# A change to a kernel

A Trainium2 kernel in Tile for eight cores. Each change is traced through the code before it is run; then its result is given, and at the end why.

## The inputs

From the reference program:

~~~python
D_MODEL = 1024
BATCH = 1
SEQ = 512
DEPTH = 1
MEM_LEN = 256
MOBA_HEADS = 8
MOBA_HEAD_DIM = 64
MOBA_BLOCK = 256
MOBA_TOPK = 3
FOX_HEADS = 8
FOX_HEAD_DIM = 64
MEM_HEADS = 4
MEM_HEAD_DIM = 128
Q_BLOCK = 128
ROPE_THETA = 500000.0
ROPE_FRACTION_DIV = 4
N_BRANCHES = 3
D_FF = ((-((-8 * D_MODEL) // 3)) + 255) // 256 * 256
NORM_EPS = 1e-6
MOBA_WIDTH = MOBA_HEADS * MOBA_HEAD_DIM
FOX_WIDTH = FOX_HEADS * FOX_HEAD_DIM
MEM_WIDTH = MEM_HEADS * MEM_HEAD_DIM
IN_SIZES = (MOBA_WIDTH,) * 3 + (FOX_WIDTH,) * 3 + (FOX_HEADS, MEM_WIDTH) + (D_MODEL,) * N_BRANCHES
D_IN = sum(IN_SIZES)
kernel_name = "hybrid_moba_fox_memory_layer"
_drawn_inputs = setup_float32
def setup_float32(seed: int = 0) -> dict:
    key = jax.random.key(0)
    ks = jax.random.split(key, 24)
    L = DEPTH
    def normal(k, shape, scale):
        return jax.random.normal(k, shape, jnp.float32) * scale
    def gain(k, shape):
        return 1.0 + 0.1 * jax.random.normal(k, shape, jnp.float32)
    return {
        "x": normal(ks[0], (BATCH, SEQ, D_MODEL), 1.0),
        "mem": normal(ks[1], (BATCH, MEM_LEN, D_MODEL), 1.0),
        "g_mix": gain(ks[2], (L, D_MODEL)),
        "w_in": normal(ks[3], (L, D_MODEL, D_IN), D_MODEL ** -0.5),
        "b_forget": 4.0 + 0.5 * jax.random.normal(ks[4], (L, FOX_HEADS), jnp.float32),
        "g_q_moba": gain(ks[5], (L, MOBA_HEAD_DIM)),
        "g_k_moba": gain(ks[6], (L, MOBA_HEAD_DIM)),
        "g_q_fox": gain(ks[7], (L, FOX_HEAD_DIM)),
        "g_k_fox": gain(ks[8], (L, FOX_HEAD_DIM)),
        "g_q_mem": gain(ks[9], (L, MEM_HEAD_DIM)),
        "g_k_mem": gain(ks[10], (L, MEM_HEAD_DIM)),
        "g_mem": gain(ks[11], (L, D_MODEL)),
        "w_mem_kv": normal(ks[12], (L, D_MODEL, 2 * MEM_WIDTH), D_MODEL ** -0.5),
        "w_br_moba": normal(ks[13], (L, MOBA_WIDTH, D_MODEL), MOBA_WIDTH ** -0.5),
        "w_br_fox": normal(ks[14], (L, FOX_WIDTH, D_MODEL), FOX_WIDTH ** -0.5),
        "w_br_mem": normal(ks[15], (L, MEM_WIDTH, D_MODEL), MEM_WIDTH ** -0.5),
        "w_out": normal(ks[16], (L, D_MODEL, D_MODEL), D_MODEL ** -0.5),
        "g_ffn": gain(ks[17], (L, D_MODEL)),
        "w_gate": normal(ks[18], (L, D_MODEL, D_FF), D_MODEL ** -0.5),
        "w_up": normal(ks[19], (L, D_MODEL, D_FF), D_MODEL ** -0.5),
        "w_down": normal(ks[20], (L, D_FF, D_MODEL), D_FF ** -0.5),
    }
def setup_float32(seed=0):
    import zlib
    import numpy as np
    out = dict(_drawn_inputs(seed))
    spreads = {}
    factors = {'g_q_moba': 5.983,
     'g_k_moba': 5.891,
     'g_q_fox': 4.584,
     'g_k_fox': 4.977,
     'g_q_mem': 8.0,
     'g_k_mem': 8.0,
     'g_mem': 6.234}
    for name, (base, spread) in spreads.items():
        noise = np.random.default_rng([zlib.crc32(name.encode()), seed]).standard_normal(out[name].shape)
        drawn = base * np.exp(spread * noise) if base else spread * noise
        out[name] = jnp.asarray(drawn.astype(out[name].dtype))
    for name, factor in factors.items():
        out[name] = (out[name] * factor).astype(out[name].dtype)
    return out
def setup_inputs():
    return {k: jnp.asarray(v).astype(jnp.bfloat16) for k, v in setup_float32(0).items()}
~~~

## The kernel

This version passes the check below.

~~~python
from contextlib import ExitStack
import ml_dtypes
import numpy as np
from concourse import mybir, bass
bf = mybir.dt.bfloat16
f32 = mybir.dt.float32
AF = mybir.ActivationFunctionType
OP = mybir.AluOpType
AX = mybir.AxisListType
G = [list(range(8))]
ALL = ("core_a", "core_b", "hbm")
EPS = 1e-6
def input_shard_spec():
    return {
        "w_br_moba": (None, None, ALL),
        "w_br_fox": (None, None, ALL),
        "w_br_mem": (None, None, ALL),
        "w_out": (None, None, ALL),
        "w_gate": (None, None, ALL),
        "w_up": (None, None, ALL),
        "w_down": (None, ALL, None),
    }
def kernel(tc, ins, outs):
    _body(tc, ins, outs)
def _body(tc, ins, outs):
    nc = tc.nc
    V, S, P, T = nc.vector, nc.scalar, nc.gpsimd, nc.tensor
    x, mem, w = ins["x"], ins["mem"], ins["w_in"]
    out = outs[0]
    S.preload_act_table_set("natural_log_exp_and_others")
    def after(a, *bs):
        for b in bs:
            tc.add_manual_dep(a.ins, b.ins.name, mybir.DependencyInfo(mybir.DependencyClass.NoSync, mybir.DependencyReason.DATA),
                              reason="engine order")
    ii = np.arange(128)
    cb = np.zeros((128, 5, 128), np.float32)
    cb[:, 0] = np.eye(128)
    cb[:, 1] = (ii[:, None] <= ii[None, :]) * -1.0
    cb[:, 2] = -1.0
    cb[:, 3] = (ii[None, :] > ii[:, None]) * -1e30
    cb[:, 4] = 2 * np.eye(128)
    inv = 1.0 / (500000.0 ** (np.arange(8) * 2.0 / 16))
    ang = (np.arange(512)[:, None] * inv[None, :])
    cf = np.zeros((128, 2, 4, 16), np.float32)
    for t in range(4):
        a = ang[t * 128:(t + 1) * 128]
        cf[:, 0, t] = np.concatenate([np.cos(a), np.cos(a)], 1)
        cf[:, 1, t] = np.concatenate([np.sin(a), -np.sin(a)], 1)
    cbd = nc.inline_tensor(cb.reshape(128, 640).astype(ml_dtypes.bfloat16))
    cfd = nc.inline_tensor(cf.reshape(128, 128))
    es = ExitStack()
    sb = es.enter_context(tc.sbuf_pool(name="sb", bufs=1))
    wk = es.enter_context(tc.sbuf_pool(name="wk", bufs=2))
    w1 = es.enter_context(tc.sbuf_pool(name="w1", bufs=1))
    banks = [es.enter_context(tc.psum_pool(name=f"bank{i}", bufs=1)) for i in range(8)]
    def bank(i, shape, dt=f32):
        return banks[i].tile(shape, dt, name=f"b{i}", tag="b")
    yall = [sb.tile([128, 8, 256], bf, name=f"yall{c}") for c in range(2)]
    ycall = sb.tile([128, 8, 256], bf, name="ycall")
    mall = [sb.tile([128, 8, 128], bf, name=f"ma{c}") for c in range(4)]
    x2all = [sb.tile([128, 8, 128], bf, name=f"xa{c}") for c in range(4)]
    drs = [sb.tile([128, 8, 128], bf, name=f"dr{rt}") for rt in range(4)]
    fas = [sb.tile([128, 8, 128], bf, name=f"fa{rt}") for rt in range(4)]
    every = [*yall, ycall, *mall, *x2all, *drs, *fas]
    cc = es.enter_context(tc.collective(replica_groups=G, shared_outs=[e[:] for e in every], sems=len(every)))
    left = list(cc.sems)
    def bcast(dst, src, pat, kind="repeat"):
        r = left.pop(0)
        inc = cc.remote_dma_broadcast_einops(dst, src, remote_sem=r, **{kind: pat})
        cc.wait_inc(r, inc, acquire=[dst])
    idt = sb.tile([128, 128], bf, name="idt")
    S.dma_start(out=idt[:], in_=cbd[:, 0:128])
    cbt = sb.tile([128, 4, 128], bf, name="cbt")
    idb, tri, triones, msk, id2 = idt[:], cbt[:, 0, :], cbt[:, 0:2, :], cbt[:, 2, :], cbt[:, 3, :]
    m1 = cbt[:, 1, :]
    xs = [sb.tile([128, 1024], bf, name=f"xs{t}") for t in range(4)]
    ms = [sb.tile([128, 1024], bf, name=f"ms{t}") for t in range(2)]
    wq = [sb.tile([128, 8, 194 - 2 * b], bf, name=f"wq{b}") for b in range(2)]
    V.memset(wq[0][:, :, 193:194], 0.0)
    wmk = sb.tile([128, 8, 128], bf, name="wmk")
    wmv = sb.tile([128, 8, 128], bf, name="wmv")
    wc = sb.tile([128, 8, 128], bf, name="wc")
    def cols(src, o, n):
        return src[0, :, bass.ds(o, n)].rearrange("(k p) c -> p k c", p=128)
    def load_x(t):
        nc.sync.dma_start(out=xs[t][:], in_=x[0, 128 * t:128 * t + 128, :])
    def load_m(t):
        nc.sync.dma_start(out=ms[t][:], in_=mem[0, 128 * t:128 * t + 128, :])
    load_x(0)
    load_x(1)
    pid = nc.sync.partition_id()
    pidv = nc.vector.partition_id()
    h2 = pid // 2
    for b in range(2):
        for j in range(3):
            nc.sync.dma_start(out=wq[1 - b][:, :, j * 64:j * 64 + 64],
                              in_=cols(w, pid * 64 + (b * 3 + j) * 512, 64))
        if b == 0:
            nc.sync.dma_start(out=wq[0][:, :, 192:193], in_=cols(w, pid + 3072, 1))
    bfo = sb.tile([128, 1], bf, name="bfo")
    nc.sync.dma_start(out=bfo[:], in_=ins["b_forget"][0:1, bass.ds(pid, 1)].to_broadcast([128, 1]))
    load_x(2)
    cft = sb.tile([128, 2, 4, 16], f32, name="cft")
    nc.sync.dma_start(out=cft[:].rearrange("p a b c -> p (a b c)"), in_=cfd[:, :])
    grope = sb.tile([128, 2, 16], bf, name="grope")
    nc.sync.dma_start(out=grope[:, 0, :], in_=ins["g_q_moba"][0:1, 0:16].to_broadcast([128, 16]))
    nc.sync.dma_start(out=grope[:, 1, :], in_=ins["g_k_moba"][0:1, 0:16].to_broadcast([128, 16]))
    nc.sync.dma_start(out=wmk[:], in_=cols(ins["w_mem_kv"], h2 * 128, 128))
    load_x(3)
    nc.sync.dma_start(out=wc[:], in_=cols(w, h2 * 128 + 3080, 128))
    nc.sync.dma_start(out=cbt[:].rearrange("p a b -> p (a b)"), in_=cbd[:, 128:640])
    load_m(0)
    load_m(1)
    gmemb = sb.tile([128, 2, 128], bf, name="gmemb")
    nc.sync.dma_start(out=gmemb[:, 0, :], in_=ins["g_q_mem"][0:1, :].to_broadcast([128, 128]))
    nc.sync.dma_start(out=gmemb[:, 1, :], in_=ins["g_k_mem"][0:1, :].to_broadcast([128, 128]))
    nc.sync.dma_start(out=wmv[:], in_=cols(ins["w_mem_kv"], h2 * 128 + 512, 128))
    grA = sb.tile([16, 128], bf, name="grA")
    S.dma_start(out=grA[0:8, :], in_=ins["g_mix"][0].rearrange("(k p) -> k p", p=128))
    S.dma_start(out=grA[8:16, :], in_=ins["g_mem"][0].rearrange("(k p) -> k p", p=128))
    grB = sb.tile([10, 128], bf, name="grB")
    P.dma_start(out=grB[0:1, 64:128], in_=ins["g_q_moba"][0:1, :])
    P.dma_start(out=grB[0:1, 0:64], in_=ins["g_q_fox"][0:1, :])
    P.dma_start(out=grB[1:2, 64:128], in_=ins["g_k_moba"][0:1, :])
    P.dma_start(out=grB[1:2, 0:64], in_=ins["g_k_fox"][0:1, :])
    P.dma_start(out=grB[2:10, :], in_=ins["g_ffn"][0].rearrange("(k p) -> k p", p=128))
    wg = sb.tile([128, 8, 384], bf, name="wg")
    for b in range(3):
        nc.sync.dma_start(out=wg[:, :, b * 128:b * 128 + 128],
                          in_=w[0, :, bass.ds(pid * 128 + 3592 + 1024 * b, 128)].rearrange("(k p) c -> p k c", p=128))
    wbr = sb.tile([128, 8, 128], bf, name="wbr")
    nc.sync.dma_start(out=wbr[64:128], in_=ins["w_br_moba"][0].rearrange("(r d) c -> d r c", d=64))
    nc.sync.dma_start(out=wbr[0:64], in_=ins["w_br_fox"][0].rearrange("(r d) c -> d r c", d=64))
    wbc = sb.tile([128, 4, 128], bf, name="wbc")
    nc.sync.dma_start(out=wbc[:], in_=ins["w_br_mem"][0].rearrange("(r d) c -> d r c", d=128))
    xo = sb.tile([128, 4, 128], bf, name="xo")
    nc.sync.dma_start(out=xo[:], in_=x[0, :, bass.ds(pid * 128, 128)].rearrange("(t p) c -> p t c", p=128))
    wo = sb.tile([128, 8, 128], bf, name="wo")
    nc.sync.dma_start(out=wo[:], in_=ins["w_out"][0].rearrange("(r d) c -> d r c", d=128))
    wgu = sb.tile([128, 2, 8, 352], bf, name="wgu")
    nc.sync.dma_start(out=wgu[:, 0], in_=ins["w_gate"][0].rearrange("(k p) c -> p k c", p=128))
    nc.sync.dma_start(out=wgu[:, 1], in_=ins["w_up"][0].rearrange("(k p) c -> p k c", p=128))
    wdn = sb.tile([128, 3, 1024], bf, name="wdn")
    nc.sync.dma_start(out=wdn[:, 0:2, :], in_=ins["w_down"][0, 0:256, :].rearrange("(k p) c -> p k c", p=128))
    nc.sync.dma_start(out=wdn[0:96, 2, :], in_=ins["w_down"][0, 256:352, :])
    with tc.manual_schedule():
        wz = sb.tile([128, 512], bf, name="wz")
        V.memset(wz[:], 0.0)
        ones = sb.tile([128, 1], bf, name="ones")
        V.memset(ones[:], 1.0)
        sel = sb.tile([33, 128], bf, name="sel")
        V.memset(sel[:], 0.0)
        V.memset(sel[0:1, :], 1.0)
        V.memset(sel[32:33, :], 1.0)
        cka = sb.tile([33, 512], bf, name="cka")
        V.memset(cka[:], 0.0)
        halfp = sb.tile([128, 1], f32, name="halfp")
        V.memset(halfp[:], -0.5)
        epst = sb.tile([128, 1], f32, name="epst")
        V.memset(epst[:], EPS)
        one1 = sb.tile([128, 1], f32, name="one1")
        V.memset(one1[:], 1.0)
        def warm(n):
            d = bank(7, [128, 512])
            for _ in range(n):
                T.matmul(d[:], lhsT=wz[:, 0:128], rhs=wz[:], start=True, stop=True)
        warm(9)
        gT = sb.tile([128, 26], f32, name="gT")
        gps = bank(6, [128, 16], bf)
        T.transpose(gps[:], grA[:], idb[0:16, 0:16])
        V.tensor_copy(gT[:, 0:16], gps[:])
        gqk = sb.tile([128, 128], f32, name="gqk")
        ropeC = sb.tile([128, 4, 2, 16], f32, name="ropeC")
        ropeS = sb.tile([128, 4, 2, 16], f32, name="ropeS")
        gqc = sb.tile([128, 1], f32, name="gqc")
        gkc = sb.tile([128, 1], f32, name="gkc")
        stat = sb.tile([128, 8, 3], f32, name="stat")
        xT = sb.tile([128, 4, 8, 128], bf, name="xT")
        mT = sb.tile([128, 2, 8, 128], bf, name="mT")
        def stats(i, src):
            sq = w1.tile([128, 1024], bf, name="sqj")
            S.activation(sq[:], src, AF.Square, accum_out=stat[:, i, 0:1])
        def rstat(i, n):
            V.tensor_scalar(stat[:, i:i + n, 2], stat[:, i:i + n, 0], EPS / 1024, EPS * EPS, OP.mult, OP.add)
            S.activation(stat[:, i:i + n, 1], stat[:, i:i + n, 0], AF.Ln, bias=epst[:], scale=1.0 / 1024)
            S.activation(stat[:, i:i + n, 1], stat[:, i:i + n, 1], AF.Exp, scale=-0.5)
        tps = {}
        fillers = []
        def gap():
            if fillers:
                fillers.pop(0)()
        def transp(key, src, b):
            tps[key] = tp = bank(b, [128, 8, 128], bf)
            for k in range(8):
                T.transpose(tp[:, k, :], src[:, k * 128:k * 128 + 128], idb)
        qT = [sb.tile([128, 2, 128], bf, name=f"qT{t}") for t in range(2)]
        kT = sb.tile([128, 4, 128], bf, name="kT")
        vv = [sb.tile([128, 2, 64], bf, name=f"vv{t}") for t in range(4)]
        lfh = sb.tile([128, 4], bf, name="lfh")
        lfl = sb.tile([128, 4], bf, name="lfl")
        ymf = [sb.tile([128, 256], bf, name=f"ymf{c}") for c in range(2)]
        def heads(pj):
            return pj[:, 0:512].rearrange("p (b c) -> p b c", b=2)
        class Pair:
            def __init__(self, p):
                self.p = p
                self.pj = [None, None]
            def proj(self, i, b):
                if self.pj[i] is None:
                    self.pj[i] = bank(2 * self.p + i, [128, 512])
                n = 193 - b
                for k in range(8):
                    T.matmul(self.pj[i][:, 256 * b:256 * b + n], lhsT=xT[:, 2 * self.p + i, k, :], rhs=wq[b][:, k, 0:n],
                             start=(k == 0), stop=(k == 7))
            def norm_sq(self, i):
                if i == 0:
                    self.sq = w1.tile([128, 2, 4, 64], f32, name="sqq")
                S.activation(self.sq[:, i].rearrange("p (b s) d -> p b (s d)", b=2), heads(self.pj[i])[:, :, 0:128], AF.Square)
            def norm_ss(self):
                p, pj = self.p, self.pj
                ps = slice(2 * p, 2 * p + 2)
                ss = wk.tile([128, 2, 4], f32, name="ss")
                V.tensor_reduce(ss[:].rearrange("p t a -> p (t a)"), self.sq[:].rearrange("p t a d -> p (t a) d"), axis=AX.X, op=OP.add)
                gap()
                V.scalar_tensor_tensor(ss[:], ss[:], 1.0 / 64, stat[:, ps, 2].unsqueeze(2).to_broadcast([128, 2, 4]), OP.mult, OP.add)
                self.sc = wk.tile([128, 2, 4], f32, name="sc")
                S.activation(self.sc[:], ss[:], AF.Ln)
                S.activation(self.sc[:], self.sc[:], AF.Exp, scale=-0.5)
            def forget(self):
                p, pj = self.p, self.pj
                ps = slice(2 * p, 2 * p + 2)
                self.z = wk.tile([128, 2], f32, name="z")
                self.fa = wk.tile([128, 2], f32, name="fa")
                for i in range(2):
                    V.scalar_tensor_tensor(self.z[:, i:i + 1], pj[i][:, 192:193], stat[:, 2 * p + i, 1:2], bfo[:], OP.mult, OP.add)
                gap()
                V.scalar_tensor_tensor(self.fa[:], self.z[:], -1.0, self.z[:], OP.mult, OP.min)
                S.activation(self.fa[:], self.fa[:], AF.Exp)
                S.activation(self.fa[:], self.fa[:], AF.Ln, bias=one1[:])
            def scale(self):
                p, pj, sc = self.p, self.pj, self.sc
                self.qk = qk = wk.tile([128, 2, 2, 2, 64], bf, name="qk")
                for i in range(2):
                    V.tensor_tensor(qk[:, i].rearrange("p s b d -> p b s d"),
                                    heads(pj[i])[:, :, 0:128].rearrange("p b (s d) -> p b s d", s=2),
                                    sc[:, i].rearrange("p (b s) -> p b s", b=2).unsqueeze(3).to_broadcast([128, 2, 2, 64]), OP.mult)
                ra = w1.tile([128, 2, 2, 2, 16], f32, name="ra")
                xr = qk[:, :, :, 1, 0:16]
                gap()
                V.tensor_tensor(ra[:, 0], xr, ropeC[:, 2 * p:2 * p + 2], OP.mult)
                V.tensor_tensor(ra[:, 1], xr, ropeS[:, 2 * p:2 * p + 2], OP.mult)
                gap()
                V.tensor_tensor(qk[:, :, :, 1, 0:8], ra[:, 0, :, :, 0:8], ra[:, 1, :, :, 8:16], OP.add)
                V.tensor_tensor(qk[:, :, :, 1, 8:16], ra[:, 0, :, :, 8:16], ra[:, 1, :, :, 0:8], OP.add)
            def lf(self):
                p, fa, z = self.p, self.fa, self.z
                V.scalar_tensor_tensor(fa[:], z[:], 0.0, fa[:], OP.min, OP.subtract)
                gap()
                V.tensor_copy(lfh[:, 2 * p:2 * p + 2], fa[:])
                gap()
                V.tensor_tensor(lfl[:, 2 * p:2 * p + 2], fa[:], lfh[:, 2 * p:2 * p + 2], OP.subtract)
            def vals(self):
                for i in range(2):
                    S.activation(vv[2 * self.p + i][:], heads(self.pj[i])[:, :, 128:192], AF.Copy, scale=stat[:, 2 * self.p + i, 1:2])
            def turn(self, bk, bq):
                p, qk = self.p, self.qk
                tk, tq = bank(bk, [128, 2, 128], bf), bank(bq, [128, 2, 128], bf)
                for s, d in ((1, tk), (0, tq)):
                    for i in range(2):
                        T.transpose(d[:, i, :], qk[:, i, s].rearrange("p b d -> p (b d)"), idb)
                V.tensor_scalar(kT[:, 2 * p:2 * p + 2, :], tk[:], gkc[:], None, OP.mult)
                S.activation(qT[p][:], tq[:], AF.Copy, scale=gqc[:])
            def cums(self, b):
                p = self.p
                ck = bank(b, [33, 2, 128])
                n = 0
                for t_ in range(2 * p + 2):
                    for l in (lfh, lfl):
                        lhs = l[:, t_:t_ + 1].to_broadcast([128, 33])
                        if t_ < 2 * p:
                            T.matmul(ck[:], lhsT=lhs, rhs=m1.unsqueeze(1).to_broadcast([128, 2, 128]), start=(n == 0), stop=False)
                        elif t_ == 2 * p:
                            T.matmul(ck[:], lhsT=lhs, rhs=triones, start=(n == 0), stop=False)
                        else:
                            T.matmul(ck[:, 1, :], lhsT=lhs, rhs=tri, start=False, stop=(l is lfl))
                        n += 1
                self.ck = ck
            def cums_hi(self):
                p, ck = self.p, self.ck
                c0 = slice(256 * p, 256 * p + 256)
                self.ckf = ckf = ck[:].rearrange("p a b -> p (a b)")
                self.tb = tb = wk.tile([33, 256], bf, name="tb")
                S.copy(tb[32:33], ckf[32:33])
                S.copy(cka[0:1, c0], ckf[0:1])
            def cums_lo(self):
                c0 = slice(256 * self.p, 256 * self.p + 256)
                V.tensor_tensor(cka[32:33, c0], self.ckf[32:33], self.tb[32:33], OP.subtract)
        class Attn:
            def __init__(self, t, *bs):
                self.t, self.n, self.bs = t, 128 * (t + 1), bs
                self.nm = w1.tile([128, 2], f32, name=f"nm{t}")
                self.rs = w1.tile([128, 2], f32, name=f"rs{t}")
                self.pr = sb.tile([128, 2, 128 * (t + 1)], bf, name=f"pr{t}")
                self.s = [None, None]
            def scores(self):
                t, n = self.t, self.n
                self.s = [bank(b, [128, n])[:] for b in self.bs]
                for h in (1, 0):
                    T.matmul(self.s[h], lhsT=qT[t // 2][h * 64:h * 64 + 64, t % 2, :],
                             rhs=kT[h * 64:h * 64 + 64, 0:t + 1, :].rearrange("p a b -> p (a b)"), start=True, stop=False)
                for h in (1, 0):
                    T.matmul(self.s[h][:, n - 128:n], lhsT=idb, rhs=msk, start=False, stop=(h == 1))
                T.matmul(self.s[0], lhsT=sel[:], rhs=cka[:, 0:n], start=False, stop=True)
            def top(self, hs=(1, 0)):
                for h in hs:
                    V.tensor_reduce(self.nm[:, h:h + 1], self.s[h], axis=AX.X, op=OP.max, negate=True)
            def exp(self, hs=(1, 0)):
                for h in hs:
                    S.activation(self.pr[:, h, :], self.s[h], AF.Exp, bias=self.nm[:, h:h + 1], accum_out=self.rs[:, h:h + 1])
            def inv(self):
                self.ri = sb.tile([128, 2], f32, name=f"ri{self.t}")
                V.reciprocal(self.ri[:], self.rs[:])
            def diag(self, E):
                self.dg = sb.tile([128, 2, 128], bf, name=f"dg{self.t}")
                for h in (1, 0):
                    E.tensor_scalar(self.dg[:, h, :], idb, self.ri[:, h:h + 1], None, OP.mult)
            def turn(self, *bs):
                t = self.t
                self.pt = [None, None]
                if len(bs) == 1:
                    self.one = bank(bs[0], [128, 2, t + 1, 128])
                    self.pt = [self.one[:, 0], self.one[:, 1]]
                else:
                    self.one = None
                    self.pt = [bank(b, [128, t + 1, 128])[:] for b in bs]
                for h in (1, 0):
                    for j in range(t + 1):
                        T.matmul(self.pt[h][:, j, :], lhsT=self.pr[:, h, j * 128:j * 128 + 128], rhs=self.dg[:, h, :], start=True, stop=True)
            def evac(self, act=True):
                p = sb.tile([128, 2, self.t + 1, 128], bf, name=f"ptb{self.t}")
                self.pts = [p[:, 0], p[:, 1]]
                if self.one is not None:
                    (S.copy if act else V.tensor_copy)(p[:], self.one[:])
                else:
                    q = sb.tile([128, self.t + 1, 128], bf, name=f"pta{self.t}")
                    self.pts[1] = q[:]
                    (S.copy if act else V.tensor_copy)(q[:], self.pt[1])
                    S.copy(p[:, 0], self.pt[0])
            def pv(self, b):
                t = self.t
                self.y = y = bank(b, [128, 128])
                for h in (1, 0):
                    for j in range(t + 1):
                        T.matmul(y[h * 64:h * 64 + 64, :], lhsT=vv[j][:, h, :], rhs=self.pts[h][:, j], start=(j == 0), stop=(j == t))
            def done(self):
                t = self.t
                V.tensor_copy(ymf[t // 2][:, (t % 2) * 128:(t % 2) * 128 + 128], self.y[:])
        wkl = sb.tile([128, 8, 128], bf, name="wkl")
        wcl = sb.tile([128, 8, 128], bf, name="wcl")
        wkh = sb.tile([128, 8, 128], bf, name="wkh")
        wch = sb.tile([128, 8, 128], bf, name="wch")
        xhT = sb.tile([128, 2, 8, 128], bf, name="xhT")
        ftmp = [sb.tile([128, 8, 128], f32, name=f"ftmp{i}") for i in range(2)]
        def fold1(src, go, tmp):
            P.tensor_tensor(tmp[:], src[:], gT[:, go:go + 8].unsqueeze(2).to_broadcast([128, 8, 128]), OP.mult)
        def fold2(tmp, hi, lo):
            P.tensor_tensor(lo[:], tmp[:], hi[:], OP.subtract)
        def foldhi(src, go, hi, ks, act=False):
            for k in ks:
                if act:
                    S.activation(hi[:, k, :], src[:, k, :], AF.Copy, scale=gT[:, go + k:go + k + 1])
                else:
                    V.tensor_scalar(hi[:, k, :], src[:, k, :], gT[:, go + k:go + k + 1], None, OP.mult)
        hv = pidv % 2
        mv = sb.tile([128, 2, 128], bf, name="mv")
        yc = sb.tile([128, 256], bf, name="yc")
        class Mem:
            def __init__(self):
                self.pj, self.hi, self.lo, self.ss, self.sc, self.th, self.tl, self.t2, self.tt = [[None, None] for _ in range(9)]
                for g in range(2):
                    self.hi[g], self.lo[g] = [sb.tile([128, 2, 128], bf, name=f"hl{n}{g}") for n in "ab"]
            def proj(self, g, b):
                self.pj[g] = pj = bank(b, [128, 2, 128])
                src, hi, lo = ((mT, wkh, wkl), (xhT, wch, wcl))[g]
                for i in range(2):
                    for k in range(8):
                        T.matmul(pj[:, i, :], lhsT=src[:, i, k, :], rhs=hi[:, k, :], start=(k == 0), stop=False)
                        T.matmul(pj[:, i, :], lhsT=src[:, i, k, :], rhs=lo[:, k, :], start=False, stop=(k == 7))
            def projv(self, b):
                pv = bank(b, [128, 2, 128])
                for i in range(2):
                    for k in range(8):
                        T.matmul(pv[:, i, :], lhsT=mT[:, i, k, :], rhs=wmv[:, k, :], start=(k == 0), stop=(k == 7))
                self.pvv = pv
            def vals(self):
                for i in range(2):
                    S.activation(mv[:, i], self.pvv[:, i], AF.Copy, scale=stat[:, 4 + i, 1:2])
            def norm_sq(self, g):
                self.sq = w1.tile([128, 2, 128], f32, name=f"sqm{g}")
                S.activation(self.sq[:], self.pj[g][:], AF.Square)
            def norm_ss(self, g):
                ss = wk.tile([128, 2], f32, name=f"ssm{g}")
                V.tensor_reduce(ss[:], self.sq[:], axis=AX.X, op=OP.add)
                V.scalar_tensor_tensor(ss[:], ss[:], 1.0 / 128, stat[:, 4 + 2 * g:6 + 2 * g, 2], OP.mult, OP.add)
                self.sc[g] = sc = wk.tile([128, 2], f32, name=f"scm{g}")
                S.activation(sc[:], ss[:], AF.Ln)
                S.activation(sc[:], sc[:], AF.Exp, scale=-0.5)
            def kfin(self):
                kf = w1.tile([128, 2, 128], f32, name="kf")
                for i in range(2):
                    V.scalar_tensor_tensor(kf[:, i], self.pj[0][:, i], self.sc[0][:, i:i + 1], gqk[:], OP.mult, OP.mult)
                self.pj[0] = kf
            def high(self, g):
                S.copy(self.hi[g][:], self.pj[g][:])
            def low(self, g):
                V.tensor_tensor(self.lo[g][:], self.pj[g][:], self.hi[g][:], OP.subtract)
            def turn(self, g, b):
                self.tt[g] = bank(b, [128, 2, 2, 128], bf)
                for j, s_ in enumerate((self.hi[g], self.lo[g])):
                    for i in range(2):
                        T.transpose(self.tt[g][:, j, i, :], s_[:, i, :], idb)
            def evac(self, g):
                self.t2[g] = t2 = sb.tile([128, 2, 2, 128], bf, name=f"hlt{g}")
                V.tensor_copy(t2[:], self.tt[g][:])
                self.th[g], self.tl[g] = t2[:, 0], t2[:, 1]
            def scores(self, b):
                self.s = s = bank(b, [128, 2, 256])
                (kh, qh), (kl, ql) = self.th, self.tl
                for t in range(2):
                    for n, (q, k) in enumerate(((qh, kh), (qh, kl), (ql, kh))):
                        T.matmul(s[:, t, :], lhsT=q[:, t, :], rhs=k.rearrange("p a b -> p (a b)"), start=(n == 0), stop=(n == 2))
            def top(self):
                mx = w1.tile([128, 2], f32, name="mxm")
                V.tensor_reduce(mx[:], self.s[:], axis=AX.X, op=OP.max)
                self.nm = w1.tile([128, 2], f32, name="nmm")
                V.scalar_tensor_tensor(self.nm[:], mx[:], -1.0, self.sc[1][:], OP.mult, OP.mult)
            def exp(self):
                self.pr = w1.tile([128, 2, 256], bf, name="prm")
                self.rs = rs = w1.tile([128, 2], f32, name="rsm")
                for t in range(2):
                    S.activation(self.pr[:, t], self.s[:, t, :], AF.Exp, bias=self.nm[:, t:t + 1], scale=self.sc[1][:, t:t + 1],
                                 accum_out=rs[:, t:t + 1])
            def diag(self):
                ri = wk.tile([128, 2], f32, name="ri")
                V.reciprocal(ri[:], self.rs[:])
                gap()
                self.dg = w1.tile([128, 2, 128], bf, name="dgm")
                for t in range(2):
                    V.tensor_scalar(self.dg[:, t, :], idb, ri[:, t:t + 1], None, OP.mult)
            def pturn(self, b):
                self.pt = pt = bank(b, [128, 2, 256])
                for t in range(2):
                    for j in range(2):
                        T.matmul(pt[:, j, t * 128:t * 128 + 128], lhsT=self.pr[:, t, j * 128:j * 128 + 128], rhs=self.dg[:, t, :],
                                 start=True, stop=True)
            def pevac(self):
                self.pts = w1.tile([128, 2, 256], bf, name="ptsm")
                V.tensor_copy(self.pts[:], self.pt[:])
            def out(self, b):
                y = bank(b, [128, 256])
                for j in range(2):
                    T.matmul(y[:], lhsT=mv[:, j], rhs=self.pts[:, j, :], start=(j == 0), stop=(j == 1))
                V.tensor_copy(yc[:], y[:])
        rb = sb.tile([128, 4], bf, name="rb")
        rbc = sb.tile([128, 512], f32, name="rbc")
        th = [sb.tile([128, 3, 256], bf, name=f"th{c}") for c in range(2)]
        gas = {}
        def rows_r(b):
            rbp = bank(b, [128, 512])
            for t in range(4):
                T.matmul(rbp[:, t * 128:t * 128 + 128], lhsT=rb[:, t:t + 1].to_broadcast([128, 128]), rhs=idb, start=True, stop=True)
            S.copy(rbc[:], rbp[:])
        def fold_wg(b):
            P.tensor_tensor(wg[:, :, b * 128:b * 128 + 128], wg[:, :, b * 128:b * 128 + 128],
                            gT[:, 0:8].unsqueeze(2).to_broadcast([128, 8, 128]), OP.mult)
        pefill = []
        def pgap(n=1):
            for _ in range(n):
                if pefill:
                    pefill.pop(0)()
        def gate(b, c, bk):
            def mm(k):
                if k == 0:
                    gas[b, c] = bank(bk, [128, 256])
                T.matmul(gas[b, c][:], lhsT=wg[:, k, b * 128:b * 128 + 128], rhs=xT[:, 2 * c:2 * c + 2, k, :], start=(k == 0), stop=(k == 7))
            pefill.extend([lambda k=k: mm(k) for k in range(8)])
        def gate_mul(b, c):
            gs = w1.tile([128, 256], bf, name=f"gs{b}{c}")
            V.tensor_tensor(gs[:], gas[b, c][:], rbc[:, 256 * c:256 * c + 256], OP.mult)
            gas[b, c] = gs
        def gate_act(b, c):
            S.activation(th[c][:, b, :], gas[b, c][:], AF.Tanh, scale=0.5)
        mms, zs, zcs = {}, {}, {}
        def branch(c, b0, b1):
            z = [bank(b0, [128, 256]), bank(b1, [128, 256])]
            for r in range(8):
                for h in range(2):
                    T.matmul(z[h][:], lhsT=wbr[h * 64:h * 64 + 64, r, :], rhs=yall[c][h * 64:h * 64 + 64, r, :],
                             start=(r == 0), stop=(r == 7))
            zs[c] = z
        def branch_mul(c):
            z = zs[c]
            mm = [wk.tile([128, 256], bf, name=f"mm{b}") for b in range(3)]
            V.scalar_tensor_tensor(mm[0][:], th[c][:, 0, :], 1.0, z[1][:], OP.add, OP.mult)
            V.scalar_tensor_tensor(mm[1][:], th[c][:, 1, :], 1.0, z[0][:], OP.add, OP.mult)
            V.tensor_tensor(mm[2][:], mm[0][:], mm[1][:], OP.add)
            mms[c] = mm[2]
        FF = ((0, 128), (128, 128), (256, 96))
        rsl = [slice(rt * 128, rt * 128 + 128) for rt in range(4)]
        st = [dict() for _ in range(4)]
        r2 = [sb.tile([128, 1], f32, name=f"r2{rt}") for rt in range(4)]
        x2o = [sb.tile([128, 128], bf, name=f"x2o{c}") for c in range(4)]
        def merge(rt, b):
            zc = bank(b, [128, 128])
            c, t = rt // 2, rt % 2
            for r in range(4):
                T.matmul(zc[:], lhsT=wbc[:, r, :], rhs=ycall[:, 2 * r + c, t * 128:t * 128 + 128], start=(r == 0), stop=(r == 3))
            zcs[rt] = zc
        def merge_mul(rt):
            c, t = rt // 2, rt % 2
            m2 = wk.tile([128, 128], bf, name="m2")
            V.scalar_tensor_tensor(m2[:], th[c][:, 2, t * 128:t * 128 + 128], 1.0, zcs[rt][:], OP.add, OP.mult)
            mg = sb.tile([128, 128], bf, name=f"mg{rt}")
            V.tensor_tensor(mg[:], m2[:], mms[c][:, t * 128:t * 128 + 128], OP.add)
            bcast(mall[rt][:], mg[:], "R p f -> S p R f")
        def proj_out(rt, b):
            xp = bank(b, [128, 128])
            T.matmul(xp[:], lhsT=xo[:, rt, :], rhs=id2, start=True, stop=False)
            for r in range(8):
                T.matmul(xp[:], lhsT=wo[:, r, :], rhs=mall[rt][:, r, :], start=False, stop=(r == 7))
            S.activation(x2o[rt][:], xp[:], AF.Copy, scale=0.5)
            bcast(x2all[rt][:], x2o[rt][:], "R p f -> S p R f")
        def sq2(rt):
            st[rt]["sq"] = sq = wk.tile([128, 8, 128], bf, name="sq2")
            V.tensor_tensor(sq[:], x2all[rt][:], x2all[rt][:], OP.mult)
        def sums(rt, b):
            sq = st[rt]["sq"]
            ssp = bank(b, [128, 1])
            for k in range(8):
                T.matmul(ssp[:], lhsT=sq[:, k, :], rhs=ones[:], start=(k == 0), stop=(k == 7))
            rr = r2[rt][:]
            V.tensor_scalar(rr, ssp[:], 1.0 / 1024, EPS, OP.mult, OP.add)
            P.tensor_tensor(rr, rr, halfp[:], OP.pow)
        def up(rt, i, b):
            st[rt][i] = gu = bank(b, [128, 352])
            for k in range(8):
                T.matmul(gu[:], lhsT=x2all[rt][:, k, :], rhs=wgu[:, i, k, :], start=(k == 0), stop=(k == 7))
        def silu(rt):
            st[rt]["sg"] = sg = wk.tile([128, 352], bf, name="sg")
            S.activation(sg[:], st[rt][0][:], AF.Silu, scale=r2[rt][:])
        def mul(rt):
            st[rt]["act"] = act = wk.tile([128, 352], bf, name="act")
            V.scalar_tensor_tensor(act[:], st[rt][1][:], r2[rt][:], st[rt]["sg"][:], OP.mult, OP.mult)
        def turn(rt, b):
            act = st[rt]["act"]
            ta = bank(b, [128, 3, 128], bf)
            for i, (o, n) in enumerate(FF):
                T.transpose(ta[0:n, i, :], act[:, o:o + n], idb)
            st[rt]["aT"] = aT = wk.tile([128, 3, 128], bf, name="aT")
            S.copy(aT[:, 0:2, :], ta[:, 0:2, :])
            S.copy(aT[0:96, 2, :], ta[0:96, 2, :])
        def down(rt, *bs):
            aT = st[rt]["aT"]
            db = wk.tile([128, 8, 128], bf, name="db")
            dbf = db[:].rearrange("p a b -> p (a b)")
            o0 = 0
            for j, b in enumerate(bs):
                w_ = 512 if j == 0 or len(bs) == 2 else 256
                dn = bank(b, [128, w_])
                for i, (o, n) in enumerate(FF):
                    T.matmul(dn[:], lhsT=aT[0:n, i, :], rhs=wdn[0:n, i, o0:o0 + w_], start=(i == 0), stop=(i == 2))
                if j == 1:
                    V.tensor_copy(dbf[:, o0:o0 + w_], dn[:])
                else:
                    S.copy(dbf[:, o0:o0 + w_], dn[:])
                o0 += w_
            bcast(drs[rt][:], db[:], "R p S f -> S p R f", "rearrange")
        def fin_v(rt, b):
            d = drs[rt]
            fo = bank(b, [128, 128])
            T.matmul(fo[:], lhsT=x2o[rt][:], rhs=idb, start=True, stop=True)
            t4 = w1.tile([128, 4, 128], f32, name="t4")
            V.tensor_tensor(t4[:], d[:, 0:4], d[:, 4:8], OP.add)
            t2 = w1.tile([128, 2, 128], f32, name="t2")
            V.tensor_tensor(t2[:], t4[:, 0:2], t4[:, 2:4], OP.add)
            t1 = w1.tile([128, 128], f32, name="t1")
            V.tensor_tensor(t1[:], t2[:, 0], fo[:], OP.add)
            fs = wk.tile([128, 128], bf, name="fs")
            V.tensor_tensor(fs[:], t1[:], t2[:, 1], OP.add)
            bcast(fas[rt][:], fs[:], "R p f -> S p R f")
            nc.sync.dma_start(out=out[0, rt * 128:rt * 128 + 128, :], in_=fas[rt][:].rearrange("p a b -> p (a b)"))
        def fin(rt, b):
            fo = bank(b, [128, 128])
            T.matmul(fo[:], lhsT=x2o[rt][:], rhs=idb, start=True, stop=False)
            for r in range(8):
                T.matmul(fo[:], lhsT=idb, rhs=drs[rt][:, r, :], start=False, stop=(r == 7))
            fs = wk.tile([128, 128], bf, name="fs")
            V.tensor_copy(fs[:], fo[:])
            bcast(fas[rt][:], fs[:], "R p f -> S p R f")
            nc.sync.dma_start(out=out[0, rt * 128:rt * 128 + 128, :], in_=fas[rt][:].rearrange("p a b -> p (a b)"))
        transp("x0", xs[0], 4)
        V.tensor_copy(xT[:, 0], tps["x0"][:])
        stats(0, xs[0][:])
        transp("x1", xs[1], 5)
        V.tensor_copy(xT[:, 1], tps["x1"][:])
        stats(1, xs[1][:])
        rstat(0, 2)
        own = sb.tile([128, 1], f32, name="own")
        V.tensor_copy(own[:], stat[:, bass.ds(hv, 1), 0])
        warm(7)
        pa, pb = Pair(0), Pair(1)
        for b in (1, 0):
            for k in range(8):
                V.tensor_scalar(wq[b][:, k, :], wq[b][:, k, :], gT[:, k:k + 1], None, OP.mult)
            if b == 1:
                pa.proj(0, b)
                pa.proj(1, b)
                transp("x2", xs[2], 4)
        stats(2, xs[2][:])
        pa.proj(0, 0)
        V.tensor_copy(xT[:, 2], tps["x2"][:])
        pa.norm_sq(0)
        pa.proj(1, 0)
        gps2 = bank(6, [128, 10], bf)
        T.transpose(gps2[:], grB[:], idb[0:10, 0:10])
        pa.norm_sq(1)
        for i in range(2):
            for tab, k in ((ropeC, 0), (ropeS, 1)):
                P.tensor_tensor(tab[:, :, i, :], cft[:, k, :, :], grope[:, i, :].unsqueeze(1).to_broadcast([128, 4, 16]), OP.mult)
        fold1(wmk, 8, ftmp[0])
        foldhi(wmk, 8, wkh, range(4))
        stats(3, xs[3][:])
        pa.norm_ss()
        pb.proj(0, 0)
        transp("x3", xs[3], 5)
        pb.proj(0, 1)
        fillers += [lambda k=k: foldhi(wmk, 8, wkh, [k]) for k in range(4, 8)]
        gap()
        S.copy(xT[:, 3], tps["x3"][:])
        pa.scale()
        gap()
        fold1(wc, 0, ftmp[1])
        fold2(ftmp[0], wkh, wkl)
        pa.vals()
        rstat(2, 2)
        pb.norm_sq(0)
        pa.forget()
        V.tensor_copy(gT[:, 16:26], gps2[:])
        fillers += [lambda k=k: foldhi(wc, 0, wch, [k]) for k in range(8)]
        gap()
        V.tensor_scalar(gqc[:], gT[:, 16:17], 0.125, None, OP.mult)
        V.tensor_copy(gkc[:], gT[:, 17:18])
        gap()
        V.memset(gqc[64:80, :], 0.125)
        V.memset(gkc[64:80, :], 1.0)
        pa.lf()
        V.tensor_copy(rb[:], stat[:, 0:4, 1])
        pb.proj(1, 0)
        pb.proj(1, 1)
        pb.norm_sq(1)
        pa.turn(4, 5)
        transp("m0", ms[0], 6)
        transp("m1", ms[1], 7)
        S.copy(mT[:, 0], tps["m0"][:])
        pb.norm_ss()
        V.tensor_copy(mT[:, 1], tps["m1"][:])
        pa.cums(0)
        while fillers:
            gap()
        P.tensor_tensor(gqk[:], gmemb[:, 0, :], gmemb[:, 1, :], OP.mult)
        P.tensor_scalar(gqk[:], gqk[:], 128 ** -0.5, None, OP.mult)
        fold2(ftmp[1], wch, wcl)
        fold1(wmv, 8, wmv)
        for b in range(3):
            fold_wg(b)
        for i in range(2):
            for k in range(8):
                P.tensor_scalar(wgu[:, i, k, :], wgu[:, i, k, :], gT[:, 18 + k:19 + k], None, OP.mult)
        pa.cums_hi()
        stats(4, ms[0][:])
        rows_r(4)
        stats(5, ms[1][:])
        a0, a1, a2, a3 = Attn(0, 4, 5), Attn(1, 3, 6), Attn(2, 4, 5), Attn(3, 2, 6)
        m = Mem()
        fillers += [pa.cums_lo]
        pb.scale()
        V.tensor_copy(xhT[:], xT[:, bass.ds(hv * 2, 2)])
        pb.forget()
        m.proj(0, 1)
        a0.scores()
        pb.turn(6, 7)
        m.norm_sq(0)
        m.proj(1, 0)
        pb.vals()
        rstat(4, 2)
        V.tensor_copy(stat[:, 6:8, :], stat[:, bass.ds(hv * 2, 2), :])
        pb.lf()
        m.norm_ss(0)
        a0.top()
        a0.exp()
        pb.cums(2)
        m.high(1)
        m.kfin()
        m.low(1)
        m.high(0)
        m.low(0)
        pb.cums_hi()
        a0.inv()
        m.turn(1, 1)
        m.turn(0, 7)
        a0.diag(V)
        m.evac(1)
        m.evac(0)
        m.norm_sq(1)
        pb.cums_lo()
        a1.scores()
        m.norm_ss(1)
        a0.turn(7)
        a1.top()
        a1.exp()
        m.scores(0)
        a0.evac()
        a2.scores()
        m.projv(1)
        m.top()
        a1.inv()
        a1.diag(V)
        m.exp()
        m.vals()
        a0.pv(7)
        a1.turn(3)
        a3.scores()
        a2.top((1,))
        a0.done()
        m.diag()
        a1.evac()
        a2.top((0,))
        a2.exp()
        m.pturn(0)
        m.pevac()
        a1.pv(3)
        a3.top((1,))
        a1.done()
        bcast(yall[0][:], ymf[0][:], "R p f -> S p R f")
        gate(0, 0, 7)
        gate(1, 0, 4)
        gate(2, 0, 5)
        pgap(2)
        m.out(1)
        bcast(ycall[:], yc[:], "R p f -> S p R f")
        a3.top((0,))
        a3.exp()
        pre = S.preload_act_table_set("silu_and_others")
        a2.inv()
        a2.diag(V)
        pgap(6)
        gate_mul(0, 0)
        pgap(8)
        gate_mul(1, 0)
        pgap(8)
        gate_mul(2, 0)
        a2.turn(0, 1)
        a2.evac(False)
        a3.inv()
        a3.diag(V)
        for b in range(3):
            gate_act(b, 0)
        branch(0, 7, 4)
        branch_mul(0)
        merge(0, 5)
        a2.pv(3)
        a3.turn(2, 6)
        merge(1, 1)
        merge_mul(0)
        merge_mul(1)
        a2.done()
        a3.evac()
        gate(0, 1, 0)
        gate(1, 1, 3)
        gate(2, 1, 4)
        pgap(8)
        a3.pv(2)
        a3.done()
        bcast(yall[1][:], ymf[1][:], "R p f -> S p R f")
        gate_mul(0, 1)
        gate_act(0, 1)
        pgap(8)
        gate_mul(1, 1)
        gate_act(1, 1)
        proj_out(0, 5)
        proj_out(1, 7)
        pgap(8)
        gate_mul(2, 1)
        gate_act(2, 1)
        branch(1, 6, 1)
        branch_mul(1)
        merge(2, 2)
        merge(3, 0)
        merge_mul(2)
        merge_mul(3)
        up(0, 0, 5)
        up(0, 1, 6)
        sq2(0)
        sums(0, 7)
        proj_out(2, 3)
        proj_out(3, 4)
        silu(0)
        mul(0)
        sq2(1)
        up(1, 0, 1)
        sums(1, 0)
        up(1, 1, 2)
        silu(1)
        mul(1)
        turn(0, 3)
        sq2(2)
        up(2, 0, 5)
        sums(2, 7)
        up(2, 1, 6)
        silu(2)
        mul(2)
        turn(1, 4)
        sq2(3)
        down(0, 0, 1)
        up(3, 0, 2)
        sums(3, 7)
        turn(2, 5)
        up(3, 1, 3)
        silu(3)
        mul(3)
        down(1, 4, 6)
        down(2, 0, 1)
        turn(3, 2)
        fin(0, 7)
        down(3, 5, 3, 4)
        fin(1, 6)
        fin(2, 0)
        fin(3, 1)
    es.close()
~~~

## The check

Each version is built for the chip and then run in the instruction-level simulator with its race detector on. The run must end, and the outputs must be finite and agree with the reference within bounds. A version can fail by a data race, a semaphore race, a deadlock, NaN or inf, wrong values, a read of memory that it has not written, or a refusal by the build. The simulator fills memory that was never written with NaN and refuses most reads of bytes that still belong to an earlier tile. Tile gives a tile its slot at its first write; tiles of one tag take their slots in the order in which the code first writes them, while other ready work may be reordered; a deadlock over slots is found when the kernel is built. The race detector takes semaphore waits and drains, with what follows from them, as order. Queue order serves between TensorE's matmuls and transposes, except in the row-tile case below; on another engine it does not order a compute instruction's write after an earlier compute instruction's read, whatever the distance. It also counts as data races, when nothing orders them, two engines on one PSUM bank and 32-partition quadrant, reads included; two matmuls from different row tiles of one tiling mode into one bank and quadrant; and two Pool instructions in which different Q7 cores both read or both write the same 16 partitions, the cores being counted from each operand's start partition. A wait on an engine's compute instruction covers its earlier compute instructions. Most reads of SBUF or PSUM bytes last written under another tensor's name are refused, padding included.

## Change 1, to the kernel above

~~~diff
--- before.py
+++ after.py
@@ -180,8 +180,11 @@
         def stats(i, src):
             sq = w1.tile([128, 1024], bf, name="sqj")
             S.activation(sq[:], src, AF.Square, accum_out=stat[:, i, 0:1])
-        def rstat(i, n):
+        def rstat_eps(i, n):
             V.tensor_scalar(stat[:, i:i + n, 2], stat[:, i:i + n, 0], EPS / 1024, EPS * EPS, OP.mult, OP.add)
+        def rstat(i, n, eps=True):
+            if eps:
+                rstat_eps(i, n)
             S.activation(stat[:, i:i + n, 1], stat[:, i:i + n, 0], AF.Ln, bias=epst[:], scale=1.0 / 1024)
             S.activation(stat[:, i:i + n, 1], stat[:, i:i + n, 1], AF.Exp, scale=-0.5)
         tps = {}
@@ -673,9 +676,8 @@
         fold1(wmv, 8, wmv)
         for b in range(3):
             fold_wg(b)
-        for i in range(2):
-            for k in range(8):
-                P.tensor_scalar(wgu[:, i, k, :], wgu[:, i, k, :], gT[:, 18 + k:19 + k], None, OP.mult)
+        for i, k in [(0, k) for k in range(8)] + [(1, k) for k in range(4)]:
+            P.tensor_scalar(wgu[:, i, k, :], wgu[:, i, k, :], gT[:, 18 + k:19 + k], None, OP.mult)
         pa.cums_hi()
         stats(4, ms[0][:])
         rows_r(4)
@@ -691,69 +693,70 @@
         pb.turn(6, 7)
         m.norm_sq(0)
         m.proj(1, 0)
+        rstat_eps(4, 2)
+        V.tensor_copy(stat[:, 6:8, 2], stat[:, bass.ds(hv * 2, 2), 2])
         pb.vals()
-        rstat(4, 2)
-        V.tensor_copy(stat[:, 6:8, :], stat[:, bass.ds(hv * 2, 2), :])
         pb.lf()
         m.norm_ss(0)
         a0.top()
-        a0.exp()
-        pb.cums(2)
         m.high(1)
         m.kfin()
         m.low(1)
         m.high(0)
         m.low(0)
-        pb.cums_hi()
-        a0.inv()
+        pb.cums(2)
         m.turn(1, 1)
         m.turn(0, 7)
+        pb.cums_hi()
+        m.evac(1)
+        m.norm_sq(1)
+        m.evac(0)
+        a0.exp()
+        a1.scores()
+        pb.cums_lo()
+        m.norm_ss(1)
+        m.scores(0)
+        a0.inv()
         a0.diag(V)
-        m.evac(1)
-        m.evac(0)
-        m.norm_sq(1)
-        pb.cums_lo()
-        a1.scores()
-        m.norm_ss(1)
+        m.top()
+        m.exp()
         a0.turn(7)
-        a1.top()
-        a1.exp()
-        m.scores(0)
-        a0.evac()
         a2.scores()
         m.projv(1)
-        m.top()
+        rstat(4, 2, False)
+        a1.top()
+        m.diag()
+        a1.exp()
+        a0.evac()
+        m.vals()
+        m.pturn(0)
         a1.inv()
         a1.diag(V)
-        m.exp()
-        m.vals()
+        m.pevac()
+        a2.top((1,))
         a0.pv(7)
+        a3.scores()
+        a2.exp((1,))
+        a2.top((0,))
+        a2.exp((0,))
         a1.turn(3)
-        a3.scores()
-        a2.top((1,))
+        a1.evac()
+        m.out(1)
+        bcast(ycall[:], yc[:], "R p f -> S p R f")
         a0.done()
-        m.diag()
-        a1.evac()
-        a2.top((0,))
-        a2.exp()
-        m.pturn(0)
-        m.pevac()
-        a1.pv(3)
-        a3.top((1,))
-        a1.done()
-        bcast(yall[0][:], ymf[0][:], "R p f -> S p R f")
         gate(0, 0, 7)
         gate(1, 0, 4)
         gate(2, 0, 5)
-        pgap(2)
-        m.out(1)
-        bcast(ycall[:], yc[:], "R p f -> S p R f")
-        a3.top((0,))
+        pgap(3)
+        a1.pv(3)
+        a1.done()
+        bcast(yall[0][:], ymf[0][:], "R p f -> S p R f")
+        a3.top()
         a3.exp()
         pre = S.preload_act_table_set("silu_and_others")
         a2.inv()
         a2.diag(V)
-        pgap(6)
+        pgap(5)
         gate_mul(0, 0)
         pgap(8)
         gate_mul(1, 0)
@@ -774,6 +777,8 @@
         merge_mul(0)
         merge_mul(1)
         a2.done()
+        for k in range(4, 8):
+            V.tensor_scalar(wgu[:, 1, k, :], wgu[:, 1, k, :], gT[:, 18 + k:19 + k], None, OP.mult)
         a3.evac()
         gate(0, 1, 0)
         gate(1, 1, 3)
~~~

### Trace

1. The hunks, in order.
 - `rstat` splits into `rstat_eps` (V, column 2 of `stat`) and `rstat(..., eps)` (S, column 1).
 - Pool's gain fold of `wgu` shrinks from 16 slices to 12. Slices (1, 4..7) move to V after `a2.done()`.
 - The main block is reordered. It touches banks 0 to 7 through tag "b" (one slot each), `stat[:, 4:8]`, and the Mem and Attn tiles. The copy into `stat[:, 6:8]` narrows to column 2. `a2.exp` is split by head.
 - The `ycall` broadcast now precedes the `yall[0]` broadcast, so they exchange entries of `left`. The gate matmuls split 3+5 instead of 2+6.

2. `stat`. Are columns 0 and 1 of rows 6 and 7, now never written, read anywhere?
 - The readers of rows 6 and 7 are `norm_ss(1)`, through `stat[:, 4 + 2 * g:6 + 2 * g, 2]`. That is column 2 only.
 - `own` uses row `hv` (0 or 1), `rb` uses rows 0:4, and `m.vals` uses rows 4 and 5.
 - The source `stat[:, bass.ds(hv * 2, 2), 2]` covers rows 0:2 or 2:4. Its column 2 was filled by `rstat(0, 2)` and `rstat(2, 2)`. Both sides are [128, 2].
 - No read of unwritten `stat` bytes remains.

3. `rstat_eps(4, 2)` reads `stat[:, 4:6, 0]`, which `stats(4)` and `stats(5)` accumulate earlier.
 - `m.norm_ss(0)` reads column 2 of rows 4 and 5 after it.
 - Column 1 comes from `rstat(4, 2, False)`, placed before `m.vals()`, its only reader `scale=stat[:, 4 + i, 1:2]`.
 - `pb.vals` uses rows 2 and 3, which were done earlier. Each reader has its writer first.

4. The banks. With one slot per bank, a new tile's first write must follow every access of the old one, or the order can close a cycle.
 - Bank 0: pa's `ck` (last read `pa.cums_lo`, popped by the first `gap()` of `pb.scale`), then `m.proj(1, 0)`, read by `high(1)`, `low(1)` and `norm_sq(1)`. Next is `m.scores(0)`, read by `m.top` and `m.exp`; then `m.pturn(0)`, read by `pevac`; then `a2.turn(0, 1)`. Each reader stands before the next writer.
 - Bank 1: `m.proj(0, 1)` (read by `norm_sq(0)` and `kfin`), `m.turn(1, 1)` (`evac(1)`), `m.projv(1)` (`vals`), `m.out(1)` (copy to `yc`), `a2.turn`. In order.
 - Bank 2: pb's projection (last read `pb.vals`), `pb.cums(2)` (`cums_hi`, then `cums_lo`), `a3.scores`, `a3.turn(2, 6)` after `a3.exp`. In order.

5. Banks 3 to 7.
 - Bank 3: pb's second projection, `a1.scores`, `a1.turn(3)` after `a1.exp`, `a1.pv(3)` after `a1.evac`, `a2.pv(3)` after `a1.done`.
 - Banks 4 and 5: `a0.scores`, then `a2.scores`, which now stands after the moved `a0.exp()`; then the gates, after both halves of `a2.exp`.
 - Bank 6: pb's `tk`, `a1.scores`, `a3.scores` after `a1.exp`.
 - Bank 7: pb's `tq`, `m.turn(0, 7)`, `a0.turn(7)` after `m.evac(0)`, `a0.pv(7)` after `a0.evac`, `gate(0, 0, 7)`. The gate's first write happens in `pgap(3)`, after `a0.done()`.
 - Every slot dependency points backward in the written order, so no slot cycle appears.

6. Data order for the moved calls.
 - `a1.scores` needs `cka[:, 0:256]`, which is pa's part. `a2.scores` needs columns 0:384 and `a3.scores` 0:512. `pb.cums_hi` and `pb.cums_lo` are both issued before `a2.scores`.
 - `m.scores` needs `th` and `tl`; both `evac` calls precede it.
 - `self.sq` is one attribute. The order is `norm_sq(0)`, `norm_ss(0)`, `norm_sq(1)`, `norm_ss(1)`, so the right tile is reduced each time.
 - `m.top` needs `sc[1]`, set by `norm_ss(1)` earlier.
 - `m.diag` follows `m.exp`, `m.pturn` follows `m.diag`, and `m.out` follows `pevac` and `vals`.
 - `a0.turn` follows `a0.diag`, and `a1.inv` follows `a1.exp`.
 - `m.diag`'s `gap()` finds `fillers` empty, so it does nothing.

7. Two engines on one bank. The Trainium skill's PSUM page says even two reads from different engines on one bank and quadrant collide, so the bank 0 reads deserve a look.
 - `high(1)` on S feeds `low(1)` on V through `hi[1]`.
 - Does `norm_sq(1)` on S come after `low(1)` on V? All three touch the same PSUM tile, and Tile serializes same-bank accesses of two engines within a tensor.
 - Data order says the same: `m.turn(1, 1)` needs `lo[1]`, and later in PE order `m.turn(0, 7)` needs `lo[0]`, while `m.high(0)` waits for `kfin`.
 - The split `a2.exp((1,))` reads bank 5 while `a2.top((0,))` reads bank 4, so the banks differ. Their `nm` and `rs` columns differ too, and each exponential follows its own maximum.

8. `wgu`. The Pool list holds (0, 0..7) and (1, 0..3), which is 12. V adds (1, 4..7), so 16 slices are each scaled exactly once.
 - V's operands are bf16 SBUF in and out, with `gT[:, 18 + k:19 + k]` as an fp32 [P, 1] scalar. k = 7 gives column 25, the last of 26, written by `V.tensor_copy(gT[:, 16:26], gps2[:])`.
 - The in-place operands coincide exactly, so a 2-port mode does not read overwritten elements.
 - Pool and V write disjoint slices. `up(0, 1, 6)`, the first reader of `wgu[:, 1]`, comes long after.
 - The Vector/Pool port lock costs time only.

9. Broadcasts. `left.pop(0)` now gives `ycall` the first semaphore and `yall[0]` the second, identically on all eight cores. Each broadcast still has its own semaphore and `wait_inc`.
 - `yc` is written in `m.out` before its send. `ymf[0]` gets columns 0:128 in `a0.done` and 128:256 in `a1.done`, both before its send.
 - The readers `branch(0, ...)` and `merge(0, 5)` come after.
 - The inner behaviour of the collective helper is not printed; nothing visible depends on which of the two goes first.

10. Gates and tables. `pgap(3)` plus `pgap(5)` completes the eight matmuls of gate 0 before `gate_mul(0, 0)`.
 - `a1.pv(3)` falls between them but writes bank 3, so the accumulation in bank 7 is not disturbed.
 - All Ln and Exp work, including `rstat(4, 2, False)` and both parts of `a2.exp`, precedes `pre = S.preload_act_table_set("silu_and_others")`. No exponential is left behind the switch.

11. Weighing. No fault was found. The riskiest new access is `a2.scores()` taking banks 4 and 5 after `a0.exp` was delayed; it is closed by `a0.exp()` standing before `a1.scores()`, well ahead of it. Next is the narrowed `stat` copy, closed by `norm_ss` reading column 2 alone. The arithmetic is unchanged, so the forecast is a pass.

Verdict before the run: it passes the check (chance of passing: 91 in 100).

### Result

The version passed the check.

## Why change 1 passed

A near version deadlocked:

~~~text
concourse.bass_interp.DeadlockException: Deadlock detected!
Tile b2_716 (needed by I-717, InstMatmult from kernel.py::284) is waiting for a slot of tag 'b' of pool 'bank2' (bufs=1); all of that tag's slots are held by b2_419.
If the tiles on a line above must be live at the same time, raise bufs= for their tag or give some of them another tag.
Core 0, ins I-718, InstMatmult from kernel.py::284 deadlocked waiting for instruction I-717, InstMatmult from kernel.py::284 to start in instruction I-718
Core 0, ins I-719, InstMatmult from kernel.py::284 deadlocked waiting for instruction I-718, InstMatmult from kernel.py::284 to start in instruction I-719
[cut]
~~~

From that version to this one:

~~~diff
--- before.py
+++ after.py
@@ -696,4 +696,5 @@
         rstat_eps(4, 2)
         V.tensor_copy(stat[:, 6:8, 2], stat[:, bass.ds(hv * 2, 2), 2])
+        pb.vals()
         pb.lf()
         m.norm_ss(0)
@@ -723,5 +724,4 @@
         a2.scores()
         m.projv(1)
-        pb.vals()
         rstat(4, 2, False)
         a1.top()
~~~

The tightest place is bank 2, which has one slot. `pb.proj(0, 0)` takes it, and `pb.cums(2)` later needs the same slot for `ck`. The old tile is free only after its last read, the `S.activation` in `pb.vals()` over `heads(self.pj[i])[:, :, 128:192]`. This version keeps `pb.vals()` ahead of `pb.cums(2)`, and `pb.vals()` waits for nothing that `pb.cums(2)` produces.

The near version had `pb.vals()` after `m.projv(1)`. There it stood on S behind `pb.cums_hi()`, which reads `ck`. So the first cums matmul waits for the slot, the slot waits for `pb.vals()`, and `pb.vals()` waits on S behind `pb.cums_hi()`, which waits for those matmuls. The message fits: `b2_716`, needed by I-717, waits because `b2_419` holds the slot of `bank2`. Counted from the hunk headers, line 284 is the `T.matmul(ck[:], ...)` under `if t_ < 2 * p:` in `cums`, which only pb reaches, so `b2_716` is its `ck`; the only tile the code writes in bank 2 before that is pb's projection, so `b2_419` is that one.

Rule, from the code's `bufs=1` banks, the check's statement on slots and the message: a bank's next tile can be written only after every reader of the old one, and those readers must not sit behind a consumer of the new tile. Other banks, such as 0 and 7, obey the same order here.

On a chip. No chip run of this version is shown, and a pass in the simulator leaves that open.

The trace in hindsight. The forecast was right. Step 4 decided it: it names `pb.vals` as the last reader of bank 2's projection, followed by `pb.cums(2)`, and finds "In order"; the near version breaks exactly that. Step 7 is false in "Data order says the same": `norm_sq(1)` runs on S behind `high(1)`, `high(0)` and `pb.cums_hi()`, and none of these waits for `low(1)`. The transposes `m.turn(1, 1)` and `m.turn(0, 7)` are on PE and feed nothing that `norm_sq(1)` reads. Only Tile's same-bank serialization orders that pair. The pass settles the bank, `stat` and `wgu` doubts for the checker; step 9 left the collective helper's inside open.

To carry over. When calls are reordered over single-slot PSUM banks, check that each bank's last reader stands, on its own engine's queue, ahead of any instruction that needs the bank's next tile.
